# A change to a kernel

A Trainium2 kernel in raw Bass. Each change is traced through the code before it is run; then its result is given, and at the end why.

## The inputs

From the reference program:

~~~python
D_MODEL = 2048
BATCH = 1
SEQ = 512
DEPTH = 1
GRID_W = 64
ROPE_THETA = 10000.0
Q_BLOCK = 128
EPS = 1e-6
HEAD_DIM = 128
HA = 8
HKV = 2
G_A = HA // HKV
HB = 8
QK_NOPE = 128
QK_ROPE = 64
V_DIM = 128
KV_RANK = 512
QK_B = QK_NOPE + QK_ROPE
W_QA = HA * HEAD_DIM
W_KA = HKV * HEAD_DIM
W_VA = HKV * HEAD_DIM
W_QB = HB * QK_B
W_CKV = KV_RANK
W_KPE = QK_ROPE
W_IN = W_QA + W_KA + W_VA + W_QB + W_CKV + W_KPE
MIX_A = HA * HEAD_DIM
MIX_B = HB * V_DIM
MIX_W = MIX_A + MIX_B
D_FF = 4 * D_MODEL
N_MOD = 6
kernel_name = "hybrid_gqa_mla_axialrope_block"
_drawn_inputs = setup_inputs
def setup_inputs(seed: int = 0) -> dict:
    key = jax.random.key(seed)
    ks = jax.random.split(key, 20)
    f = jnp.float32
    def w(k, shape, fan_in):
        return jax.random.normal(k, shape, f) * (fan_in ** -0.5)
    def gain(k, shape):
        return 1.0 + 0.05 * jax.random.normal(k, shape, f)
    L = DEPTH
    return {
        "x": jax.random.normal(ks[0], (BATCH, SEQ, D_MODEL), f),
        "c": jax.random.normal(ks[1], (BATCH, D_MODEL), f),
        "w_ada": w(ks[2], (L, D_MODEL, N_MOD * D_MODEL), D_MODEL),
        "b_ada": 0.02 * jax.random.normal(ks[3], (L, N_MOD * D_MODEL), f),
        "g_pre_attn": gain(ks[4], (L, D_MODEL)),
        "w_in": w(ks[5], (L, D_MODEL, W_IN), D_MODEL),
        "g_q_a": gain(ks[6], (L, HEAD_DIM)),
        "g_k_a": gain(ks[7], (L, HEAD_DIM)),
        "g_ckv": gain(ks[8], (L, KV_RANK)),
        "w_kv_b": w(ks[9], (L, KV_RANK, HB * (QK_NOPE + V_DIM)), KV_RANK),
        "g_out_a": gain(ks[10], (L, MIX_A)),
        "g_out_b": gain(ks[11], (L, MIX_B)),
        "w_out": w(ks[12], (L, MIX_W, D_MODEL), MIX_W),
        "g_post_attn": gain(ks[13], (L, D_MODEL)),
        "g_pre_mlp": gain(ks[14], (L, D_MODEL)),
        "w_mlp_in": w(ks[15], (L, D_MODEL, D_FF), D_MODEL),
        "w_mlp_out": w(ks[16], (L, D_FF, D_MODEL), D_FF),
        "g_post_mlp": gain(ks[17], (L, D_MODEL)),
    }
def setup_inputs(seed=0):
    import zlib
    import numpy as np
    out = dict(_drawn_inputs(seed))
    spreads = {}
    factors = {'g_pre_attn': 7.518,
     'g_q_a': 8.0,
     'g_k_a': 8.0,
     'g_ckv': 3.505,
     'g_out_a': 3.224,
     'g_out_b': 3.352}
    for name, (base, spread) in spreads.items():
        noise = np.random.default_rng([zlib.crc32(name.encode()), seed]).standard_normal(out[name].shape)
        drawn = base * np.exp(spread * noise) if base else spread * noise
        out[name] = __import__('jax').numpy.asarray(drawn.astype(out[name].dtype))
    for name, factor in factors.items():
        out[name] = (out[name] * factor).astype(out[name].dtype)
    return out
~~~

## The kernel

This version passes the check below. Parts that the changes do not touch are left out, as marked.

~~~python
import math
from contextlib import ExitStack
import numpy as np
import concourse.bass as bass
from concourse import mybir
F32, F32R = mybir.dt.float32, mybir.dt.float32r
ACT, ALU, AX = mybir.ActivationFunctionType, mybir.AluOpType, mybir.AxisListType
P = 128
T = 512
NT = T // P
D = 2048
KD = D // P
COLS = 512
NB = D // COLS
QROWS = 2
RING = 4
HEADS = 8
RANK = 512
KR = RANK // P
ROPE_B = 64
D_FF = 4 * D
GROUPS = 8
FCH = D_FF // GROUPS // P
EPS = 1e-6
SCALE_A = 1.0 / math.sqrt(128)
SCALE_B = 1.0 / math.sqrt(128 + ROPE_B)
# ... lines 27 to 35 stand in the diff
def w_after(c):
    return {1: 0, 3: 1, 5: 2, 6: 3} if c < NB else {1: 0, 3: 1, 5: 2}
# ... lines 38 to 45 left out
    after = [u for u, w in w_after(c).items() if w == i][0]
# ... lines 47 to 49 left out
PROJ_RAW = phase_raw(MODS) + 3
PROJ_W = start_n(MODS, 0)
PROJ_BLOCKS = 4
def has_third(b, j):
    return b in (1, PROJ_BLOCKS) or j < 4
def proj_raw(b, j):
    return PROJ_RAW + sum(2 + has_third(c, i) for c in range(1, b + 1) for i in range(UNITS_D) if c < b or i < j)
KV_RAW = proj_raw(PROJ_BLOCKS + 1, 0)
KV_W = PROJ_W + PROJ_BLOCKS * UNITS_D
# ... lines 59 to 84 left out
class At:
    depth = RING
    def __init__(self, const, i=None, per=0):
        assert per % RING == 0
        self.const, self.i, self.per = const, i, per
    def slot(self):
        return self.const % RING
    def count(self, times=1, more=0, each=1):
# ... lines 93 to 103 stand in the diff
    def step(self, instruction):
        instruction.then_inc(self.sem, 1)
        self.n += 1
        self.engine.wait_ge(self.sem, self.loop + self.n)
    def enter(self, i, per):
        self.loop, self.at, self.per = i * per, self.n, per
# ... lines 110 to 112 left out
def build(nc, a, out, x1_dram, y_dram):
    with ExitStack() as ctx:
        sem = lambda name: ctx.enter_context(nc.semaphore(name))
        base, KB = 16512, 1024
        room = ctx.enter_context(nc.sbuf_tensor("room", [P, 53000], F32))
        def sb(name, kb, shape, dtype=F32):
            size = int(np.prod(shape)) * 4
            assert int(kb * KB) + size <= 53000 * 4, name
            return nc.alloc_sbuf_tensor_at(name, [P] + list(shape), dtype, offset=base + int(kb * KB))
# ... lines 122 to 127 left out
        ident = small("ident", [P])
        rot = small("rot", [P])
        ones = small("ones", [P])
# ... lines 131 to 138 left out
        mod_m = small("mod_m", [2 * KD])
# ... lines 140 to 151 left out
        hi = [sb(f"hi{i}", 20 + 4 * i, [QROWS, COLS], F32R) for i in range(RING)]
        lo = [sb(f"lo{i}", 36 + 4 * i, [QROWS, COLS], F32R) for i in range(RING)]
        x_tok = [sb(f"x_tok{t}", at, [D]) for t, at in enumerate((148, 156, 180, 116))]
# ... lines 155 to 161 stand in the diff
        for name, at in (("q", 100), ("qr", 178)):
            stage[name] = (sb(f"{name}_hi", at, [2, T], F32R), sb(f"{name}_lo", at + 4, [2, T], F32R))
        o_hi, o_lo = sb("o_hi", 52, [KD, T], F32R), sb("o_lo", 84, [KD, T], F32R)
        h2_hi, h2_lo = sb("h2_hi", 52, [KD, T], F32R), sb("h2_lo", 84, [KD, T], F32R)
        x_t = sb("x_t", 116, [KD, T])
# ... lines 167 to 179 stand in the diff
        q_park = sb("q_park", 156, [4, T])
        mod_acc = [sb(f"mod_acc{i}", at, [HALF]) for i, at in enumerate((180, 152, 180, 180))]
# ... lines 182 to 186 left out
        tok = sb("tok", 194, [NT, COLS])
# ... lines 188 to 190 left out
        c_hi, c_lo = sb("c_hi", 186, [KR, T], F32R), sb("c_lo", 148, [KR, T], F32R)
# ... lines 192 to 214 left out
        psum = ctx.enter_context(nc.psum_tensor("bank", [P, 8, COLS], F32))
        bank = [psum[:, i, :] for i in range(8)]
        sets = (bank[0:4], bank[4:8])
# ... lines 218 to 228 left out
        x_d = a["x"].rearrange("b (t p) d -> (b t) p d", p=P)
# ... lines 230 to 235 left out
        raw_used, hi_ready, w_used = sems("raw_used hi_ready w_used")
        dve_own, pool_own = sems("dve_own pool_own")
        x_landed = [sem(f"x_landed{i}") for i in range(NT)]
        vec_landed, const_landed, tab_landed, ones_ready = sems("vec_landed const_landed tab_landed ones_ready")
        vec_turned, vec_ready, exp_c = sems("vec_turned vec_ready exp_c")
        half_summed, heads_out, bias_added = sems("half_summed heads_out bias_added")
        x_sq, x_var, x_sqrt, x_normed, x_turned, x_t_ready = sems("x_sq x_var x_sqrt x_normed x_turned x_t_ready")
        mod_summed, mod_reduced, mod_read = sems("mod_summed mod_reduced mod_read")
        cols_ready, h_hi_ready, h_ready = sems("cols_ready h_hi_ready h_ready")
        copied, c_sq, var_ready, sqrt_ready, rstd_ready = sems("copied c_sq var_ready sqrt_ready rstd_ready")
        tok_ready, turned, turned_out = sems("tok_ready turned turned_out")
        kr_copied, kr_turned, kr_sum, kr_hi_done, kr_ready = sems("kr_copied kr_turned kr_sum kr_hi_done kr_ready")
        c_hi_done, c_ready, kg_hi_done, kg_ready = sems("c_hi_done c_ready kg_hi_done kg_ready")
        q_hi_done, k_hi_done, qk_ready, v_hi_done, v_ready = sems("q_hi_done k_hi_done qk_ready v_hi_done v_ready")
        s_done, nb_ready, exp_done, rt_ready, p_act_ready, p_dve_ready = sems("s_done nb_ready exp_done rt_ready p_act_ready p_dve_ready")
        p_turned, pt_hi_done, pt_done, pv_done, o_done = sems("p_turned pt_hi_done pt_done pv_done o_done")
        sq_ready, sq_reduced, r_var, r_sqrt, r_ready = sems("sq_ready sq_reduced r_var r_sqrt r_ready")
        o_hi_done, o_ready, a_out, b_tile, b_sum, z_done, row_done = sems("o_hi_done o_ready a_out b_tile b_sum z_done row_done")
# ... lines 254 to 272 left out
        TURNS = [4, 4, 4, 2, 4]
# ... lines 274 to 279 stand in the diff
        def at_out(n, j):
            r = 3 * j if j < 4 else 2 * j + 4
            if isinstance(n, int):
                return At(OUT_RAW + OUT_RAW_N * n + r), At(OUT_W + OUT_W_N * n + j)
            return At(OUT_RAW + r, n, OUT_RAW_N), At(OUT_W + j, n, OUT_W_N)
# ... lines 285 to 293 left out
        def gate_units(g, j):
# ... lines 295 to 299 left out
            ks = [g * 2 + i // 2] + ([2 * (GROUPS - 1) + i // 2] if first else [])
# ... lines 301 to 323 left out
        def _(sp):
# ... lines 325 to 342 left out
            def start_weights(c, i):
# ... lines 344 to 351 left out
                sp.wait_ge(raw_used, at.count(1, 1 - at.depth))
                for to, width, cols in parts:
                    dst = raw[at.slot()][:].rearrange("p q n -> p (q n)")[:, to:to + 4 * width].rearrange("p (q n) -> p q n", q=4)
# ... lines 355 to 360 stand in the diff
            for i in range(3):
# ... lines 362 to 368 stand in the diff
                            sp.dma_start(raw[at.slot()][:, q, :].rearrange("p (h e) -> p h e", h=HEADS),
                                         q_b[j, :, q, :, P:P + ROPE_B]).then_inc(raw_landed[at.slot()], 16)
# ... lines 371 to 488 left out
            for t in range(NT):
                for half in range(2):
                    sp.wait_ge(out_ready, 4 * t + 2 * half + 2)
                    cols = slice(half * D // 2, (half + 1) * D // 2)
                    sp.dma_start(out_d[t][:, cols], x1_back[t][:, cols]).then_inc(out_saved, 16)
            sp.wait_ge(out_saved, 16 * 2 * NT)
        landings = [0] * START_RING
        landed_at = {}
        twice = [start_w(c, i) for c in range(NB) for i in range(3)] + [start_w(c, 2) for c in range(NB, MODS)]
# ... lines 498 to 504 stand in the diff
            if at.const < OUT_RAW:
                assert at.i is None
                value = landed_at[at.const]
            else:
                slot = at.slot()
# ... lines 510 to 512 left out
            engine.wait_ge(raw_landed[at.slot()], value)
        @block.scalar
        def _(act):
            def split_hi(r, w, pairs=None):
                wait_raw(act, r)
                if w.i is not None or w.const >= RING:
                    act.wait_ge(w_used, w.count(1, 1 - RING))
                for dst, src in (pairs or [(hi[w.slot()][:], raw[r.slot()][:])]):
# ... lines 521 to 529 stand in the diff
                act.wait_ge(x_var, t + 1)
                nc.scalar.activation(stat_s[:, t, 0:1], stat_v[:, t, 0:1], ACT.Sqrt).then_inc(x_sqrt, 1)
            for t in range(NT):
                act.wait_ge(x_landed[t], 16)
# ... lines 534 to 543 left out
            def start_w_hi(c, i):
                at, w = StartAt(start_w(c, i)), At(start_n(c, i))
                flat = lambda x: x[:].rearrange("p q n -> p (q n)")
                dst, src = flat(hi[w.slot()]), flat(raw[at.slot()])
                if c < NB:
                    n = HALF if i < 3 else COLS
                    split_hi(at, w, [(dst[:, 0:n], src[:, 0:n])])
                elif i < 2:
                    split_hi(at, w)
                else:
                    dup = dst[:, 0:COLS].rearrange("p (k m e) -> p k m e", k=4, m=2)
                    one = src[:, 0:4 * ROPE_B].rearrange("p (k e) -> p k e", k=4)
                    split_hi(at, w, [(dup[:, :, m, :], one) for m in range(2)] + [(dst[:, COLS:HALF], src[:, 4 * ROPE_B:4 * ROPE_B + COLS])])
            def start_h(c):
                act.wait_ge(cols_ready, c + 1)
                if c >= NB:
                    act.wait_ge(w_used, start_n(c - NB, 3) + 1)
                for j in range(4):
# ... lines 562 to 567 stand in the diff
                            ins = nc.scalar.activation(dst, x_at(k), ACT.Copy, scale=g)
                        else:
                            ins = nc.scalar.activation(dst, x_at(k), ACT.Identity, scale=g, bias=b)
                    ins.then_inc(h_hi_ready, 1)
# ... lines 572 to 580 stand in the diff
            for c in range(1, NB):
# ... lines 582 to 594 left out
            for c in range(NB + 1, MODS):
                start_w_hi(c, 0)
                start_h(c)
# ... lines 598 to 604 stand in the diff
                    act.dma_start(rot[:], a["rot"]).then_inc(tab_landed, 16)
                    act.dma_start(tab_t[:], a["tab_t"]).then_inc(tab_landed, 16)
                    act.dma_start(tab_a[:], a["tab_a"]).then_inc(tab_landed, 16)
# ... lines 608 to 619 stand in the diff
                elif b <= 4:
                    for t in range(NT):
                        nc.scalar.activation(tok[:, t, :], s[t][:], ACT.Copy).then_inc(copied, 1)
                elif b <= 6:
                    for n in range(4):
                        nc.scalar.activation(k_nope[:, 4 * (b - 5) + n, :], s[n][:], ACT.Copy).then_inc(copied, 1)
                else:
                    for t in range(NT):
                        dst = v_lat[:, t, 4 * (b - 7):4 * (b - 7) + 4, :].rearrange("p h e -> p (h e)")
                        nc.scalar.activation(dst, s[t][:], ACT.Copy).then_inc(copied, 1)
            def turned_copy(b):
                for n in range(TURNS[b]):
                    act.wait_ge(turned, TURNS_SUM[b] + n + 1)
                    src = sets[b % 2][n][:]
                    if b == 0:
                        k = 3 * KD + 2 * HEADS + n
                        nc.scalar.activation(ckv[:, n, :], src, ACT.Copy, scale=gains[:, k:k + 1]).then_inc(turned_out, 1)
                    elif b == 3:
                        nc.scalar.activation(k_gqa[:, n, :], src, ACT.Copy).then_inc(turned_out, 1)
                    else:
# ... lines 640 to 646 stand in the diff
                    split_hi(*proj_at(b, j))
                    if b == 1 and j == 0:
                        act.wait_ge(w_used, PROJ_W)
                        nc.scalar.activation(tmp[0][:], bank[4][:], ACT.Copy).then_inc(kr_copied, 1)
                        nc.scalar.activation(q_o[:, HEADS + QH, :], bank[5][:], ACT.Copy, scale=SCALE_B).then_inc(heads_out, 1)
# ... lines 652 to 663 left out
                    if j == 5 and b == 1:
                        act.wait_ge(rstd_ready, 1)
                        for t in range(NT):
                            nc.scalar.activation(tok[:, t, :], sets[0][t][:], ACT.Copy, scale=rstd[:, t, 0:1]).then_inc(copied, 1)
                    if j == 7 and b == 1:
# ... lines 669 to 678 stand in the diff
                    act.wait_ge(s_done, H * 4 - 4)
                if grp:
                    act.wait_ge(bias_added, QH)
                nc.scalar.activation(flat(stage["q"][0][:, bass.ds(h & 1, 1), :]), flat(q_o[:, bass.ds(h + grp * HEADS, 1), :]), ACT.Copy).then_inc(q_hi_done, 1)
            def stage_k(h, pair=None):
                if pair is not None:
                    nc.scalar.activation(flat(stage["qr"][0][:, bass.ds(pair & 1, 1), :]), flat(q_rot[:, bass.ds(pair, 1), :]), ACT.Copy)
                nc.scalar.activation(flat(stage["k"][0][:, bass.ds(h & 1, 1), :]), flat(k_nope[:, bass.ds(h, 1), :]), ACT.Copy).then_inc(k_hi_done, 1)
            def values_hi(dst, g):
# ... lines 688 to 693 stand in the diff
                    b = 4 + (j - 3) // 2
                    act.wait_ge(w_used, KV_W if b == 4 else KV_W + 2 * (b - 4))
                    if b == 4:
                        act.wait_ge(turned, TURNS_SUM[4])
                    copy_out(b)
                if j == 6:
                    act.wait_ge(mod_read, MODS + 2)
# ... lines 701 to 703 left out
                if j == 4:
                    nc.scalar.activation(kg_hi[:], k_gqa[:], ACT.Copy).then_inc(kg_hi_done, 1)
# ... lines 706 to 710 left out
            values_hi(vg1, 1)
# ... lines 712 to 722 stand in the diff
            def stage_values(h):
                nc.scalar.activation(stage["v"][0][:].rearrange("p (c e) -> p c e", c=NT), v_lat[:, :, bass.ds(h, 1), :].rearrange("p t a e -> p t (a e)"),
                                     ACT.Copy).then_inc(v_hi_done, 1)
            def exp(t, H):
                act.wait_ge(nb_ready, H * 4 + (t + 1))
                nc.scalar.activation(prob[:, t, :], bank[t][:], ACT.Exp, bias=top[:, t:t + 1], accum_out=total[:, t:t + 1]).then_inc(exp_done, 1)
# ... lines 729 to 739 left out
            def attend(cur, nxt, after, pair=None):
# ... lines 741 to 759 left out
                if nxt:
                    exp(1, nxt[2])
                    normalise(0, nxt[2])
                    exp(2, nxt[2])
                    normalise(1, nxt[2])
# ... lines 765 to 777 stand in the diff
            attend(A(HEADS - 2), A(HEADS - 1), B(0), 0)
            attend(A(HEADS - 1), B(0), B(1))
            with act.Fori(0, HEADS // 2 - 1) as p:
# ... lines 781 to 787 stand in the diff
            act.wait_ge(s_done, 4 * 2 * HEADS)
            act.wait_ge(pt_done, 4 * 2 * HEADS)
            for k in range(KD):
                if k == KD - 1:
                    act.wait_ge(o_done, 2 * HEADS)
                nc.scalar.activation(o_hi[:, k, :], q_o[:, k, :], ACT.Copy, scale=gains[:, 3 * KD + k:3 * KD + k + 1]).then_inc(o_hi_done, 1)
# ... lines 794 to 935 left out
        def _(dve):
            own = Chain(dve, dve_own)
            tt, ts, stt = nc.vector.tensor_tensor, nc.vector.tensor_scalar, nc.vector.scalar_tensor_tensor
            def split_lo(r, w, pairs=None):
                dve.wait_ge(hi_ready, w.count(1, 1))
                for dst, src, high in (pairs or [(lo[w.slot()][:], raw[r.slot()][:], hi[w.slot()][:])]):
                    ins = tt(dst, src, high.bitcast(F32), ALU.subtract)
                ins.then_inc(raw_used, 1)
# ... lines 944 to 998 left out
            def columns(c):
                dve.wait_ge(mod_reduced, c + 1)
                src, cb = bank[7][:, 4 * (c % 2):4 * (c % 2) + 4], c % NB
                if c < NB:
                    own.step(tt(gsc_a[:, cb, :], src, bias[:, KD + 4 * cb:KD + 4 * cb + 4], ALU.add))
                    dve.sem_inc(mod_read, 1)
                    stt(gsc_a[:, cb, :], gsc_a[:, cb, :], 1.0, gains[:, KD + 4 * cb:KD + 4 * cb + 4], ALU.add, ALU.mult).then_inc(cols_ready, 1)
                else:
                    own.step(tt(shf_a[:, cb, :], src, bias[:, 4 * cb:4 * cb + 4], ALU.add))
                    dve.sem_inc(mod_read, 1)
                    dve.sem_inc(cols_ready, 1)
# ... lines 1010 to 1027 left out
            def x_scale(t):
                dve.wait_ge(x_sqrt, t + 1)
                own.step(nc.vector.reciprocal(rstd[:, t, 0:1], stat_s[:, t, 0:1]))
                ts(x_tok[t][:], x_tok[t][:], rstd[:, t, 0:1], None, ALU.mult).then_inc(x_normed, 1)
            def norm_x(u):
                if u % 2:
                    t = u // 2
                    dve.wait_ge(x_sq, t + 1)
                    ts(stat_v[:, t, 0:1], stat[:, t, 0:1], 1.0 / D, EPS, ALU.mult, ALU.add).then_inc(x_var, 1)
                    if t:
# ... lines 1038 to 1044 stand in the diff
                    if u in w_after(s - 1):
                        start_w_lo(s - 1, w_after(s - 1)[u])
                return at
            for s in range(MODS):
# ... lines 1049 to 1054 stand in the diff
            h_low(4 * MODS - 3)
            start_w_lo(MODS - 1, 1)
            h_low(4 * MODS - 2)
# ... lines 1058 to 1079 left out
            def add_bias(at, k):
# ... lines 1081 to 1087 left out
                ins.then_inc(raw_used, 1)
                dve.wait_ge(raw_used, at.count(1, 1))
# ... lines 1090 to 1096 stand in the diff
                        nc.vector.tensor_copy(mod_m[:, 0:8], sets[0][0][:, 0:8]).then_inc(mod_read, 1)
                    if b < PROJ_BLOCKS:
                        modulate_wide(at.plus(1), UNITS_D * ((b - 1) % 2) + j, mod_acc[(b - 1) // 2][:], b % 2 == 1 and j == 0)
# ... lines 1100 to 1189 left out
            def modulate_out(n, j, at=None):
                at = at or at_out(n, j)[0]
                if j >= 4:
                    modulate_wide(at.plus(1), n * 4 + (j - 4), mod_acc[3][:], False)
                    return
                acc = ga_acc[:, bass.ds(n & 1, 1), :].rearrange("p a n -> p (a n)") if not isinstance(n, int) else ga_acc[:, n & 1, :]
                for m in range(2):
                    modulate(at.plus(1 + m), 2 * j + m, acc)
                if j == 3:
                    dve.sem_inc(ga_summed, 1)
            def out_units(n, js):
                for j in js:
                    split_lo(*at_out(n, j))
                    modulate_out(n, j)
            def next_out_units(n):
                for j in range(4):
                    r = at_out(n, j)[0].plus(OUT_RAW_N)
                    split_lo(r, at_out(n, j)[1].plus(OUT_W_N))
                    if j == 2:
                        combine(n)
# ... lines 1210 to 1219 stand in the diff
                cut = lambda x: x.rearrange("p (c e) -> p c e", c=NT)
                tt(cut(stage["v"][1][:]), src.rearrange("p t a e -> p t (a e)"), cut(stage["v"][0][:].bitcast(F32)), ALU.subtract).then_inc(v_ready, 1)
# ... lines 1222 to 1224 left out
            def invert(t, H):
                dve.wait_ge(exp_done, H * 4 + (t + 1))
# ... lines 1227 to 1236 left out
            def attend(cur, nxt, after, pair=None):
# ... lines 1238 to 1259 left out
                if nxt:
                    if cur[0] or not after or after[0]:
                        row_max(2, nxt[2])
                        invert(1, nxt[2])
                        row_max(3, nxt[2])
                    invert(2, nxt[2])
# ... lines 1266 to 1278 stand in the diff
                attend(A(h), A(h + 1), A(h + 2))
# ... lines 1280 to 1282 left out
            with dve.Fori(0, HEADS // 2 - 1) as p:
                own.enter(p, 4)
                attend(B(2 * p), B(2 * p + 1), B(2 * p + 2), p + 1)
# ... lines 1286 to 1292 stand in the diff
            own.step(nc.vector.memset(mod_acc[3][:], 0.0))
            for k in range(KD):
                dve.wait_ge(o_hi_done, k + 1)
                stt(o_lo[:, k, :], q_o[:, k, :], gains[:, 3 * KD + k:3 * KD + k + 1], o_hi[:, k, :].bitcast(F32), ALU.mult, ALU.subtract).then_inc(o_ready, 1)
            dve.wait_ge(sq_reduced, 1)
            own.step(ts(stat_v[:, 0:2, :], bank[7][:, 16:24].rearrange("p (g t) -> p g t", g=2), 1.0 / (HEADS * P), EPS, ALU.mult, ALU.add))
            dve.sem_inc(r_var, 1)
# ... lines 1300 to 1555 left out
        def _(pe):
            mm = nc.tensor.matmul
            def unit_tokens(w, acc, act_hi, act_lo, k0, first, last):
# ... lines 1559 to 1567 left out
            def unit_columns(w, acc, act_hi, act_lo, k0, first, last):
# ... lines 1569 to 1576 left out
                ins.then_inc(w_used, 1)
            pe.wait_ge(const_landed, 16)
            pe.wait_ge(vec_landed, 16 * 7)
# ... lines 1580 to 1589 stand in the diff
                if s:
                    pe.wait_ge(mod_read, s)
                for j in range(4):
                    for m in range(2):
                        c = 4 * (s % 2) + j
                        ins = mm(bank[7][:, c:c + 1], sum_at(s, m)[:, j * P:(j + 1) * P], ones[:, 0:1], start=m == 0, stop=m == 1)
                ins.then_inc(mod_reduced, 1)
# ... lines 1597 to 1615 left out
            def rotary_unit(cb):
                c = NB + cb
                pe.wait_ge(raw_used, start_w(c, 2) + 1)
                s = At(start_n(c, 2)).slot()
                for kk in range(4):
                    k = 4 * cb + kk
                    for m in range(2):
                        wh, wl = (x[s][:].rearrange("p q n -> p (q n)")[:, m * COLS + kk * P:m * COLS + (kk + 1) * P] for x in (hi, lo))
                        mm(bank[4 + m][:], wh, h_hi[:, k, :], start=k == 0, stop=False)
                        mm(bank[4 + m][:], wh, h_lo[:, k, :], start=False, stop=False)
# ... lines 1626 to 1656 stand in the diff
                    pe.wait_ge(heads_out, 4)
                latent_unit(cb, 0)
                latent_unit(cb, 1)
                if cb < NB - 1:
                    reduce_start(NB + 1 + cb)
                if cb == 0:
                    pe.wait_ge(heads_out, 6)
# ... lines 1664 to 1674 left out
            for b in range(1, PROJ_BLOCKS + 1):
                for j in range(UNITS_D):
                    w = PROJ_W + UNITS_D * (b - 1) + j
                    pe.wait_ge(raw_used, proj_raw(b, j) + 1)
# ... lines 1679 to 1685 stand in the diff
                            pe.wait_ge(copied, 4 * (b - 1))
                            if b == 4:
                                pe.wait_ge(mod_read, MODS + 1)
                    unit_tokens(At(w), sets[b % 2], h_hi, h_lo, QROWS * j, j == 0, j == UNITS_D - 1)
                    if j == 4 and b == 1:
                        pe.wait_ge(tab_landed, 16 * 6)
                        pe.wait_ge(c_sq, 4)
                        pe.wait_ge(copied, 4)
# ... lines 1694 to 1700 left out
                    if j == 4 and b == 4:
# ... lines 1702 to 1707 left out
                        ins.then_inc(mod_reduced, 1)
                    if j == 6:
                        if b >= 3:
                            pe.wait_ge(mod_read, MODS + b - 2)
# ... lines 1712 to 1737 stand in the diff
                if t == 0:
                    pe.wait_ge(qk_ready, H + 1)
                one = lambda x, i: x[:, bass.ds(i, 1), :].rearrange("p a n -> p (a n)")
                cut = lambda x, i: x[:, i, t * P:(t + 1) * P]
                qh, ql = (cut(x, at % 2) for x in stage["q"])
                kh, kl = (one(x, at % 2 if grp else h // 4) for x in stage["k"])
                mm(bank[t][:], qh, kh, start=True, stop=False)
                mm(bank[t][:], qh, kl, start=False, stop=False)
                ins = mm(bank[t][:], ql, kh, start=False, stop=not grp)
                if grp:
                    rh, rl = (cut(x, at // 2 % 2) for x in stage["qr"])
                    krh, krl = (x[:, at % 2, :] for x in (kr_hi, kr_lo))
                    mm(bank[t][:], rh, krh, start=False, stop=False)
                    mm(bank[t][:], rh, krl, start=False, stop=False)
                    ins = mm(bank[t][:], rl, krh, start=False, stop=True)
                ins.then_inc(s_done, 1)
            def turn_probs(t, H):
# ... lines 1755 to 1763 left out
                for c in range(NT):
# ... lines 1765 to 1773 stand in the diff
                if nxt:
                    for t in range(1, NT):
# ... lines 1776 to 1781 stand in the diff
                    v = slice(c * P, (c + 1) * P)
                    mm(bank[6][:], vh[:, v], pt_hi[:, c, :], start=c == 0, stop=False)
                    mm(bank[6][:], vh[:, v], pt_lo[:, c, :], start=False, stop=False)
                    ins = mm(bank[6][:], vl[:, v], pt_hi[:, c, :], start=False, stop=c == NT - 1)
# ... lines 1786 to 1794 stand in the diff
            attend(HEADS - 1, (1, 0, HEADS, 0), vg1, 2)
# ... lines 1796 to 1945 left out
        def _(pool):
            own = Chain(pool, pool_own)
# ... lines 1948 to 1954 stand in the diff
            own.step(nc.gpsimd.memset(kr_lo[0:64, 1, :].bitcast(F32), 0.0))
            def add_squares(H, grp):
# ... lines 1957 to 1959 left out
                tt(sq_sum[:, grp, :], sq_sum[:, grp, :], sq[:], ALU.add).then_inc(sq_ready, 1)
            pool.wait_ge(mod_reduced, MODS + 3)
# ... lines 1962 to 2032 left out
~~~

## The check

Each version is built for the chip and then run in the instruction-level simulator with its race detector on. The run must end, and the outputs must be finite and agree with the reference within bounds. A version can fail by a data race, a semaphore race, a deadlock, NaN or inf, wrong values, a read of memory that it has not written, or a refusal by the build. The simulator fills memory that was never written with NaN and refuses most reads of bytes that still belong to an earlier tile.

## Change 1, to the kernel above

~~~diff
--- before.py
+++ after.py
@@ -27,9 +27,8 @@
 SH_A, SC_A, GT_A, SH_M, SC_M, GT_M = [i * D for i in range(6)]
 UNITS_D = KD // QROWS
 TURN_BANK = (4, 5, 7, 4)
-X_BANKS = (0, 1, 2, 3, 4, 5, 6, 3, 4, 5, 6, 7, 4, 5, 6, 7)
-ROT_BANKS = (4, 5, 7, 6)
-START_RING = 2 * RING
+X_BANKS = (0, 1, 2, 3, 4, 5, 6, 7, 4, 5, 6, 7, 4, 5, 6, 7)
+START_RING, PROJ_RING = 2 * RING, 6
 HALF = 2 * COLS
 QH = 7
 MODS = 2 * NB
@@ -93,11 +92,15 @@
         fixed = times * (self.const // each) + more
         return fixed if self.i is None else self.i * (times * self.per // each) + fixed
     def plus(self, n):
-        return At(self.const + n, self.i, self.per)
+        return type(self)(self.const + n, self.i, self.per)
 class StartAt(At):
     depth = START_RING
     def slot(self):
         return (self.const - PROJ_RAW) % START_RING
+class ProjAt(At):
+    depth = PROJ_RING
+    def slot(self):
+        return (self.const - PROJ_RAW) % PROJ_RING
 class Chain:
     def __init__(self, engine, sem):
         self.engine, self.sem, self.n, self.loop = engine, sem, 0, 0
@@ -155,7 +158,7 @@
         h_hi, h_lo = sb("h_hi", 52, [KD, T], F32R), sb("h_lo", 84, [KD, T], F32R)
         prob = sb("prob", 52, [NT, T])
         kg_hi, kg_lo = sb("kg_hi", 60, [2, T], F32R), sb("kg_lo", 64, [2, T], F32R)
-        vg1 = (sb("vg1_hi", 156, [T], F32R), sb("vg1_lo", 158, [T], F32R))
+        vg1 = (sb("vg1_hi", 164, [T], F32R), sb("vg1_lo", 166, [T], F32R))
         k_nope = sb("k_nope", 68, [HEADS, T])
         v_lat = sb("v_lat", 84, [NT, HEADS, P])
         stage = {"v": (sb("v_hi", 108, [T], F32R), sb("v_lo", 110, [T], F32R)), "k": (kg_hi, kg_lo)}
@@ -167,13 +170,13 @@
         x_at = lambda k: x_t[:, KD - 1 - k, :]
         q_o = sb("q_o", 116, [2 * HEADS, T])
         z_tok = sb("z_tok", 116, [NT, D])
-        q_rot = sb("q_rot", 148, [HEADS // 2, T])
-        k_gqa = sb("k_gqa", 156, [2, T])
-        v_gqa = sb("v_gqa", 160, [NT, 2, P])
-        kr_hi, kr_lo = sb("kr_hi", 164, [2, T], F32R), sb("kr_lo", 168, [2, T], F32R)
+        q_rot = sb("q_rot", 168, [HEADS // 2, T])
+        k_gqa = sb("k_gqa", 164, [2, T])
+        v_gqa = sb("v_gqa", 168, [NT, 2, P])
+        kr_hi, kr_lo = sb("kr_hi", 156, [2, T], F32R), sb("kr_lo", 160, [2, T], F32R)
         ckv = sb("ckv", 172, [KR, T])
-        sq = sb("sq", 172, [T])
-        sq_sum = sb("sq_sum", 174, [2, T])
+        sq = sb("sq", 176, [T])
+        sq_sum = sb("sq_sum", 112, [2, T])
         x_res = sb("x_res", 148, [NT, D])
         start_acc = [sb(f"start_acc{i}", at, [COLS]) for i, at in enumerate((188, 190, 192, 202, 148, 150, 152, 154))]
         sum_at = lambda s, q: start_acc[(4 if s >= 2 else 0) + 2 * (s % 2) + q]
@@ -274,6 +277,8 @@
         STATS = {1: 1, 2: 4, 3: 4, 4: 2}
         TURNS_SUM = [int(np.sum(TURNS[:b])) for b in range(len(TURNS) + 1)]
         w_q = a["w_in"].rearrange("l (k p) n -> (l k) p n", p=P)[:, :, Q_B:Q_B + 192 * HEADS].rearrange("k p (h e) -> k p h e", h=HEADS)
+        def raw_at(b, j):
+            return (ProjAt if b < PROJ_BLOCKS else At)(proj_raw(b, j))
         def bias_row(b, j):
             return {1: 0, 2: UNITS_D, 3: UNITS_D + 4}[b] + j
         block = ctx.enter_context(nc.Block())
@@ -355,6 +360,8 @@
                     sp.dma_start(dst, w_in4[c % NB, :, :, cols]).then_inc(raw_landed[at.slot()], 16)
             for s in range(MODS):
                 for u in range(UNITS_D):
+                    if s == 0 and u % 2 == 0:
+                        sp.dma_start(x_tok[u // 2][:], x_d[u // 2]).then_inc(x_landed[u // 2], 16)
                     load(StartAt(start_mod(s, u)), w_ada[u, :, :, (SC_A if s < NB else SH_A) + COLS * (s % NB):][:, :, 0:COLS])
                     if s and u in w_after(s - 1):
                         start_weights(s - 1, w_after(s - 1)[u])
@@ -362,7 +369,7 @@
                 start_weights(MODS - 1, i)
             for b in range(1, PROJ_BLOCKS + 1):
                 for j in range(UNITS_D):
-                    at = At(proj_raw(b, j))
+                    at = raw_at(b, j)
                     if PROJ[b] == "rot":
                         sp.wait_ge(raw_used, at.count(1, 1 - RING))
                         for q in range(QROWS):
@@ -498,7 +505,7 @@
         twice += [proj_raw(PROJ_BLOCKS, j) for j in range(UNITS_D)] + [KV_RAW + 2 * j for j in range(KV_UNITS)]
         for r in range(OUT_RAW):
             two = r in twice
-            slot = (StartAt if r < PROJ_RAW else At)(r).slot()
+            slot = (StartAt if r < PROJ_RAW else ProjAt if r < proj_raw(PROJ_BLOCKS, 0) else At)(r).slot()
             landings[slot] += 32 if two else 16
             landed_at[r] = landings[slot]
         def wait_raw(engine, at):
@@ -521,9 +528,7 @@
                     ins = nc.scalar.activation(dst, src, ACT.Copy)
                 ins.then_inc(hi_ready, 1)
             def proj_at(b, j):
-                return At(proj_raw(b, j)), At(PROJ_W + UNITS_D * (b - 1) + j)
-            for t in range(NT):
-                act.dma_start(x_tok[t][:], x_d[t]).then_inc(x_landed[t], 16)
+                return raw_at(b, j), At(PROJ_W + UNITS_D * (b - 1) + j)
             act.wait_ge(vec_ready, 2)
             nc.scalar.activation(silu_t[:], gains[:, 0:KD], ACT.Exp, scale=-1.0).then_inc(exp_c, 1)
             def x_root(t):
@@ -562,6 +567,8 @@
                     n, k = 4 * c + j, (4 * c + j) % KD
                     if n >= 4:
                         act.wait_ge(h_ready, n - 3)
+                    if c < NB:
+                        act.wait_ge(x_t_ready, n + 1)
                     g, b = gsc_a[:, c % NB, j:j + 1], shf_a[:, c % NB, j:j + 1]
                     for dst in (h_f32[j][:], h_hi[:, k, :]):
                         if c < NB:
@@ -572,9 +579,9 @@
             def head_park(h, dst):
                 act.wait_ge(w_used, start_n(NB - 1, h // 2) + 1)
                 nc.scalar.activation(dst, bank[h][:], ACT.Copy, scale=SCALE_B).then_inc(heads_out, 1)
+            start_w_hi(0, 0)
             x_copies(0)
             start_h(0)
-            start_w_hi(0, 0)
             for i in range(1, 4):
                 x_copies(i)
                 start_w_hi(0, i)
@@ -598,7 +605,7 @@
                 if c == NB + 1:
                     act.wait_ge(h_hi_ready, KD + 8)
                     act.wait_ge(heads_out, 4)
-                    nc.scalar.activation(q_o[:, HEADS:HEADS + 4, :], q_park[:], ACT.Copy)
+                    nc.scalar.activation(q_o[:, HEADS:HEADS + 4, :], q_park[:], ACT.Copy).then_inc(heads_out, 1)
                 start_w_hi(c, 1)
                 start_w_hi(c, 2)
                 if c == NB + 1:
@@ -608,12 +615,13 @@
                     act.dma_start(tab_b[:], a["tab_b"]).then_inc(tab_landed, 16)
                     act.dma_start(g_q[:], a["g_q_a"].partition_broadcast(P)[:, 0, :]).then_inc(tab_landed, 16)
                     act.dma_start(g_k[:], a["g_k_a"].partition_broadcast(P)[:, 0, :]).then_inc(tab_landed, 16)
-            def copy_out(b):
-                s = sets[b % 2]
+            def copy_out(b, s=None):
+                s = s or sets[b % 2]
                 if b == 0:
                     for t in range(NT):
                         nc.scalar.activation(tok[:, t, :], s[t][:], ACT.Square, accum_out=stat[:, t, 0:1]).then_inc(c_sq, 1)
                 elif b == 3:
+                    act.wait_ge(raw_used, proj_raw(PROJ_BLOCKS, 0))
                     for t in range(NT):
                         nc.scalar.activation(tok[:, t, 0:2 * P], s[t][:, 0:2 * P], ACT.Copy)
                         nc.scalar.activation(v_gqa[:, t, :, :].rearrange("p g e -> p (g e)"), s[t][:, 2 * P:4 * P], ACT.Copy).then_inc(copied, 1)
@@ -640,7 +648,7 @@
                         nc.scalar.activation(q_o[:, 4 * (b - 1) + n, :], src, ACT.Copy, scale=SCALE_A).then_inc(turned_out, 1)
             def rot_copy(n):
                 act.wait_ge(turned, TURNS_SUM[4] + n + 1)
-                nc.scalar.activation(q_rot[:, n, :], bank[ROT_BANKS[n]][:], ACT.Copy, scale=SCALE_B).then_inc(turned_out, 1)
+                nc.scalar.activation(q_rot[:, n, :], bank[n][:], ACT.Copy, scale=SCALE_B).then_inc(turned_out, 1)
             roots = 0
             for b in range(1, PROJ_BLOCKS + 1):
                 for j in range(UNITS_D):
@@ -669,10 +677,6 @@
                         act.wait_ge(kr_sum, 1)
                         nc.scalar.activation(kr_hi[0:64, 0, :], tmp[0][0:64, :], ACT.Copy)
                         nc.scalar.activation(kr_hi[64:128, 1, :], tmp[0][64:128, :], ACT.Copy).then_inc(kr_hi_done, 1)
-            act.wait_ge(turned_out, TURNS_SUM[1])
-            act.wait_ge(tok_ready, 4 * 3)
-            for k in range(KR):
-                nc.scalar.activation(c_hi[:, k, :], ckv[:, k, :], ACT.Copy).then_inc(c_hi_done, 1)
             flat = lambda x: x.rearrange("p a n -> p (a n)")
             def stage_q(grp, h, H):
                 if not isinstance(H, int) or H >= 2:
@@ -688,6 +692,11 @@
                 nc.scalar.activation(dst[0][:].rearrange("p (c e) -> p c e", c=NT), v_gqa[:, :, g, :], ACT.Copy).then_inc(v_hi_done, 1)
             for j in range(KV_UNITS):
                 split_hi(At(KV_RAW + 2 * j), At(KV_W + j))
+                if j == 0:
+                    act.wait_ge(turned_out, TURNS_SUM[1])
+                    act.wait_ge(tok_ready, 4 * 3)
+                    for k in range(KR):
+                        nc.scalar.activation(c_hi[:, k, :], ckv[:, k, :], ACT.Copy).then_inc(c_hi_done, 1)
                 if j == 2:
                     turned_copy(3)
                 if j % 2 and j >= 3:
@@ -712,11 +721,10 @@
             split_hi(*at_out(0, 0))
             act.wait_ge(w_used, KV_W + 6)
             copy_out(7)
+            act.wait_ge(v_ready, 2)
+            for n in range(4):
+                rot_copy(n)
             split_hi(*at_out(0, 1))
-            split_hi(*at_out(0, 2))
-            act.wait_ge(w_used, KV_W + 8)
-            copy_out(8)
-            split_hi(*at_out(0, 3))
             def out_his(n, js):
                 for j in js:
                     split_hi(*at_out(n, j))
@@ -765,13 +773,12 @@
                     exp(NT - 1, nxt[2])
             A = lambda h: (0, h, h)
             B = lambda h: (1, h, h + HEADS)
-            for n in range(3):
-                rot_copy(n)
             for t in range(NT):
                 exp(t, 0)
                 if 0 < t < 3:
                     normalise(t - 1, 0)
-            rot_copy(3)
+            act.wait_ge(w_used, KV_W + 8)
+            copy_out(8, sets[1])
             attend(A(0), A(1), A(2))
             with act.Fori(1, HEADS - 2) as h:
                 attend(A(h), A(h + 1), A(h + 2))
@@ -781,7 +788,9 @@
                 attend(B(2 * p), B(2 * p + 1), B(2 * p + 2), p + 1)
                 attend(B(2 * p + 1), B(2 * p + 2), B(2 * p + 3))
             attend(B(HEADS - 2), B(HEADS - 1), None)
+            split_hi(*at_out(0, 2))
             attend(B(HEADS - 1), None, None)
+            split_hi(*at_out(0, 3))
             act.wait_ge(pv_done, 2 * HEADS)
             head_out(2 * HEADS)
             head_squares(2 * HEADS)
@@ -1038,7 +1047,7 @@
                         x_scale(t - 1)
             def between(s):
                 def at(u):
-                    if u == 0:
+                    if u == 1 and s > 1:
                         columns(s - 1)
                     if u in (2, 3, 4, 5):
                         h_low(4 * (s - 1) + u - 2)
@@ -1049,6 +1058,7 @@
                 modulate_start(s, between(s) if s else norm_x)
                 if s == 0:
                     x_scale(NT - 1)
+                    columns(0)
             columns(MODS - 1)
             start_w_lo(MODS - 1, 0)
             h_low(4 * MODS - 4)
@@ -1090,7 +1100,7 @@
             for b in range(1, PROJ_BLOCKS + 1):
                 heads = {2: 4, 3: 4, 4: 2}.get(b)
                 for j in range(UNITS_D):
-                    at = At(proj_raw(b, j))
+                    at = raw_at(b, j)
                     split_lo(at, At(PROJ_W + UNITS_D * (b - 1) + j))
                     if j == 0 and b == 4:
                         dve.wait_ge(mod_reduced, MODS + 1)
@@ -1210,10 +1220,6 @@
                     modulate_out(n + 1, j, r)
             values_lo(vg1, 1, 2)
             out_units(0, range(2))
-            dve.wait_ge(mod_reduced, MODS + 3)
-            own.step(nc.vector.tensor_copy(mod_m[:, 16:24], bank[6][:, 0:8]))
-            dve.sem_inc(mod_read, 1)
-            out_units(0, range(2, 3))
             def stage_values(h, H):
                 dve.wait_ge(v_hi_done, H - (HEADS - 3))
                 src = v_lat[:, :, bass.ds(h, 1), :]
@@ -1266,13 +1272,14 @@
                     invert(NT - 1, nxt[2])
             A = lambda h: (0, h, h)
             B = lambda h: (1, h, h + HEADS)
-            split_lo(*at_out(0, 3))
             for t in range(NT):
                 row_max(t, 0)
                 if t:
                     invert(t - 1, 0)
             invert(NT - 1, 0)
-            modulate_out(0, 3)
+            dve.wait_ge(mod_reduced, MODS + 3)
+            own.step(nc.vector.tensor_copy(mod_m[:, 16:24], bank[6][:, 0:8]))
+            dve.sem_inc(mod_read, 1)
             attend(A(0), A(1), A(2))
             with dve.Fori(1, HEADS - 2) as h:
                 own.enter(h - 1, 2)
@@ -1286,7 +1293,9 @@
                 attend(B(2 * p + 1), B(2 * p + 2), B(2 * p + 3))
             own.leave(HEADS // 2 - 1)
             attend(B(HEADS - 2), B(HEADS - 1), None)
+            out_units(0, range(2, 3))
             attend(B(HEADS - 1), None, None)
+            out_units(0, range(3, 4))
             own.step(tt(gsc_m[:], mod_m[:, 0:KD], bias[:, SC_M // P:SC_M // P + KD], ALU.add))
             own.step(stt(gsc_m[:], gsc_m[:], 1.0, gains[:, 2 * KD:3 * KD], ALU.add, ALU.mult))
             tt(shf_m[:, 0:8], mod_m[:, KD:KD + 8], bias[:, SH_M // P:SH_M // P + 8], ALU.add)
@@ -1580,10 +1589,12 @@
             width = 3 * KD + 2 * HEADS + KR
             nc.tensor.transpose(bank[4][:, 0:width], vec_rows[0:width, 0, :], ident[0:width, 0:width]).then_inc(vec_turned, 1)
             nc.tensor.transpose(bank[5][:, 0:6 * KD], vec_rows[0:6 * KD, 1, :], ident[0:6 * KD, 0:6 * KD]).then_inc(vec_turned, 1)
-            def turn_x(cb):
-                for k in range(4 * cb, 4 * cb + 4):
+            def turn_x(k, t):
+                return nc.tensor.transpose(bank[X_BANKS[k]][:, t * P:(t + 1) * P], x_tok[t][:, k * P:(k + 1) * P], ident[:])
+            def turn_xs(ks):
+                for k in ks:
                     for t in range(NT):
-                        ins = nc.tensor.transpose(bank[X_BANKS[k]][:, t * P:(t + 1) * P], x_tok[t][:, k * P:(k + 1) * P], ident[:])
+                        ins = turn_x(k, t)
                     ins.then_inc(x_turned, 1)
             def reduce_start(s):
                 pe.wait_ge(mod_summed, s + 1)
@@ -1626,31 +1637,32 @@
                         ins = mm(bank[4 + m][:], wl, h_hi[:, k, :], start=False, stop=k == KD - 1)
                 ins.then_inc(w_used, 1)
             pe.wait_ge(vec_ready, 2)
-            pe.wait_ge(x_normed, NT)
-            turn_x(0)
-            pe.wait_ge(x_t_ready, 4)
-            turn_x(1)
             pe.wait_ge(ones_ready, 1)
-            reduce_start(0)
+            for t in range(NT):
+                if t == NT - 1:
+                    reduce_start(0)
+                pe.wait_ge(x_normed, t + 1)
+                for k in range(7):
+                    ins = turn_x(k, t)
+                    if t == NT - 1:
+                        ins.then_inc(x_turned, 1)
+            pe.wait_ge(mod_read, 1)
+            turn_xs([7])
             head_unit(0, 0)
             pe.wait_ge(x_t_ready, 8)
-            pe.wait_ge(mod_read, 1)
-            turn_x(2)
+            turn_xs(range(8, 12))
             head_unit(0, 1)
             pe.wait_ge(x_t_ready, 12)
-            turn_x(3)
+            turn_xs(range(12, KD))
             pe.wait_ge(x_t_ready, KD)
+            reduce_start(1)
             head_unit(0, 2)
-            reduce_start(1)
             head_unit(0, 3)
             for cb in range(1, NB):
                 head_unit(cb, 0)
                 head_unit(cb, 1)
-                if cb == NB - 1:
-                    reduce_start(NB)
+                reduce_start(cb + 1)
                 head_unit(cb, 2)
-                if cb < NB - 1:
-                    reduce_start(cb + 1)
                 head_unit(cb, 3)
             for cb in range(NB):
                 if cb == 0:
@@ -1679,7 +1691,7 @@
                     if j == 0:
                         if b == 1:
                             pe.wait_ge(kr_copied, 1)
-                            pe.wait_ge(heads_out, HEADS)
+                            pe.wait_ge(heads_out, HEADS + 1)
                             pe.wait_ge(mod_read, MODS)
                         else:
                             pe.wait_ge(turned_out, TURNS_SUM[b - 1])
@@ -1712,26 +1724,26 @@
                         turn(b - 1)
             def turn_rot(n):
                 for t in range(NT):
-                    ins = nc.tensor.transpose(bank[ROT_BANKS[n]][:, t * P:(t + 1) * P], tok[:, t, n * P:(n + 1) * P], ident[:])
+                    ins = nc.tensor.transpose(bank[n][:, t * P:(t + 1) * P], tok[:, t, n * P:(n + 1) * P], ident[:])
                 ins.then_inc(turned, 1)
-            for i, b in enumerate((5, 6, 7, 8)):
+            def latent_out(b, j, s):
+                pe.wait_ge(raw_used, KV_RAW + 2 * (2 * (b - 5) + j) + 1)
+                unit = unit_columns if b < 7 else unit_tokens
+                unit(At(KV_W + 2 * (b - 5) + j), s, c_hi, c_lo, 2 * j, j == 0, j == 1)
+            for b in (5, 6, 7):
                 pe.wait_ge(copied, 4 * (b - 1))
                 if b == 5:
                     pe.wait_ge(turned_out, TURNS_SUM[4])
                     pe.wait_ge(c_ready, KR)
                 for j in range(2):
-                    pe.wait_ge(raw_used, KV_RAW + 2 * (2 * i + j) + 1)
-                    unit = unit_columns if b < 7 else unit_tokens
-                    unit(At(KV_W + 2 * i + j), sets[b % 2], c_hi, c_lo, 2 * j, j == 0, j == 1)
-            pe.wait_ge(mod_summed, MODS + 3)
+                    latent_out(b, j, sets[b % 2])
+            pe.wait_ge(tok_ready, 4 * 4)
+            pe.wait_ge(copied, 4 * 7)
+            for n in range(4):
+                turn_rot(n)
             pe.wait_ge(copied, 4 * 8)
-            for n in range(8):
-                ins = mm(bank[6][:, n:n + 1], mod_acc[2][:, n * P:(n + 1) * P], ones[:, 0:1], start=True, stop=True)
-            ins.then_inc(mod_reduced, 1)
-            pe.wait_ge(tok_ready, 4 * 4)
-            for n in range(3):
-                turn_rot(n)
-            pe.wait_ge(copied, 4 * 9)
+            latent_out(8, 0, sets[1])
+            pe.wait_ge(turned_out, TURNS_SUM[5])
             pe.wait_ge(kr_ready, 1)
             pe.wait_ge(kg_ready, 1)
             def scores(grp, h, H, t, at):
@@ -1765,9 +1777,17 @@
                     ins = nc.tensor.transpose(bank[TURN_BANK[t]][:, c * P:(c + 1) * P], prob[:, t, c * P:(c + 1) * P], ident[:])
                 ins.then_inc(p_turned, 1)
             def attend(H, nxt, values, values_n):
+                if H == 0:
+                    pe.wait_ge(exp_done, 1)
+                    scores(*nxt[0:3], 0, nxt[3])
+                    pe.wait_ge(mod_summed, MODS + 3)
+                    pe.wait_ge(copied, 4 * 9)
+                    for n in range(8):
+                        ins = mm(bank[6][:, n:n + 1], mod_acc[2][:, n * P:(n + 1) * P], ones[:, 0:1], start=True, stop=True)
+                    ins.then_inc(mod_reduced, 1)
                 turn_probs(0, H)
                 turn_probs(1, H)
-                if nxt:
+                if H and nxt:
                     scores(*nxt[0:3], 0, nxt[3])
                 turn_probs(2, H)
                 turn_probs(3, H)
@@ -1776,6 +1796,8 @@
                         scores(*nxt[0:3], t, nxt[3])
                 pe.wait_ge(pt_done, H * 4 + 4)
                 pe.wait_ge(v_ready, values_n)
+                if H == 0:
+                    pe.wait_ge(mod_read, MODS + 3)
                 pe.wait_ge(o_done, H)
                 vh, vl = values
                 for c in range(NT):
@@ -1786,9 +1808,7 @@
                 ins.then_inc(pv_done, 1)
             for t in range(NT):
                 scores(0, 0, 0, t, 0)
-            pe.wait_ge(mod_read, MODS + 3)
-            turn_rot(3)
-            pe.wait_ge(turned_out, TURNS_SUM[5])
+            latent_out(8, 1, sets[1])
             vg0 = stage["v"]
             for h in range(HEADS - 1):
                 attend(h, (0, h + 1, h + 1, h + 1), *((vg0, 1) if h < HEADS // 2 else (vg1, 2)))
@@ -1948,7 +1968,7 @@
             tt = nc.gpsimd.tensor_tensor
             nc.gpsimd.memset(ones[:], 1.0).then_inc(ones_ready, 1)
             pool.wait_ge(ones_ready, 1)
-            pool.wait_ge(raw_used, PROJ_RAW)
+            pool.wait_ge(heads_out, HEADS)
             own.step(nc.gpsimd.memset(kr_hi[64:128, 0, :].bitcast(F32), 0.0))
             own.step(nc.gpsimd.memset(kr_hi[0:64, 1, :].bitcast(F32), 0.0))
             own.step(nc.gpsimd.memset(kr_lo[64:128, 0, :].bitcast(F32), 0.0))
~~~

### Trace

1. Diff order.
- X_BANKS[7] becomes bank 7, ROT_BANKS goes, PROJ_RING is 6.
- `ProjAt` slots raw units of blocks 1 to 3 modulo 6; `raw_at` selects it.
- SBUF moves (KiB): vg1 164, q_rot 168, k_gqa 164, v_gqa 168, kr_hi/lo 156/160, sq 176, sq_sum 112.
- SP, not ACT, loads x_tok.
- `landed_at` follows the new slots.
- ACT: start_w_hi(0, 0) goes first, start_h gains an x_t_ready wait, the q_park copy increments heads_out, copy_out(3) waits on raw_used, c_hi, rot_copy, copy_out(8) and split_hi(at_out(0, 2..3)) move.
- DVE: columns, the mod_m copy and out units 2 and 3 move.
- PE: x turns and reductions are reordered, turn_rot uses banks 0 to 3, latent block 8 is split, and the bank 6 reduction moves into attend H=0.
- Pool waits on heads_out.

2. Do the rings join safely? The printed schedule gives phases of 8, then four of 12, then three of 11, and 3 more: PROJ_RAW = 92. Blocks 1 to 3 hold 24 + 20 + 20 = 64 units, so block 4 begins at 156. Unit 92 takes slot 0, last used by unit 84, and its wait covers units through 86. In block 3 the last four units (152 to 155) sit at offsets 60 to 63, slots 0 to 3. Unit 156 takes slot 156 % 4 = 0, and `at.count(1, 1 - RING)` = 153 covers unit 152. Unit 157 matches 153, and so on. The join is exact, and `landed_at` uses the same three classes.

3. Does the new start order deadlock? PE turns x_tok 0 to 2 into banks 0 to 6, then reduce_start(0) waits on mod_summed 1. DVE reaches that in modulate_start(0), whose norm_x calls scale tiles 0 to 2. DVE then scales tile 3 and waits in columns(0) for mod_reduced 1, which PE has already issued before waiting on x_normed 4. Bank 7's turn waits `mod_read, 1`. No cycle. Later, reduce_start(cb + 1) needs phase cb + 1, which includes start_w_lo(cb, 3). Its four weights fill the four w slots, and those need only block cb-1 used, which PE did earlier.

4. Pool memsets of kr at 156 to 164 lie over q_park (156 to 164). heads_out gets 7 parks and the q_park copy before the bank 5 copy, which comes in projection b=1. `pool.wait_ge(heads_out, HEADS)` therefore implies the q_park read. PE's b=1 wait of HEADS + 1 = 9 counts the bank 5 copy.

5. q_rot covers 168 to 176, over v_gqa (168 to 172) and half of ckv (172 to 180). `act.wait_ge(v_ready, 2)` follows both reads of v_gqa by values_lo; PE's latent blocks waited c_ready KR, and ACT's copy_out(7) waits for those blocks, so ckv is dead. vg1 still covers k_gqa as before the move; the lines just before values_hi(vg1, 1) are left out.

6. PE's latent 8 goes to banks 4 to 7 after copied 32. With the extra four rstd copies, block b ends at 4(b + 1), so 32 is block 7, the last user of those banks, and 28 frees banks 0 to 3 for turn_rot. In attend H=0, exp_done 1 frees bank 0, and copied 36 frees banks 4 to 7 before bank 6 and the turns are written. ACT's copy_out(8) waits for w_used KV_W + 8, which PE issues through latent_out(8, 1) before attend. DVE waits for mod_reduced MODS + 3 only after its row_max and invert of head 0. The early score needs qk_ready 2: stage_q's guard `H >= 2` fits heads 0 and 1 being staged beforehand, though the call lines are left out.

7. sq_sum at 112 has shape [2, T], 4096 bytes: group 0 at 112 to 114 KiB, group 1 at 114 to 116. h_lo and o_lo both start at 84 with [KD, T], 32 KiB, so each ends at 116. h_lo is dead by attention. Pool's first wait before this stage is mod_reduced MODS + 3, after the projections. stage v ends at 112 and v_lat at 100, so nothing else intrudes during attention.

8. What of o_lo? Its row k lies at 84 + 2k, so row 14 is exactly sq_sum group 0 and row 15 is group 1. Formerly sq_sum at 174 to 178 was outside it. DVE writes
`dve.wait_ge(o_hi_done, k + 1)` then `stt(o_lo[:, k, :], ...)`
for all 16 rows, and only afterwards runs `dve.wait_ge(sq_reduced, 1)`. That wait marks the end of the reduction of sq_sum (bank 7 columns 16 to 24, over both groups).

9. Could another wait order the reduction before row 14? ACT's order is split_hi, attend(B(7)), split_hi, wait pv_done 16, head_out(16), head_squares(16), wait s_done 64 and pt_done 64, then o_hi rows. Row 15 adds only o_done 16. pv_done orders the PV reads of stage v, hence rows 12 and 13 are covered; s_done and pt_done concern scores and probabilities. None of these is PE's reading of `sq_sum`.

10. DVE's own printed lines before the loop: out_units(0, 2), attend, out_units(0, 3), the gsc_m and shf_m steps, memset of mod_acc[3]. split_lo waits for hi_ready from an ACT split issued before the final pv_done wait. The `own.step` calls wait on DVE itself. No sq_ready or sq_reduced appears. head_squares' body is left out; it may wait for an earlier sq to be consumed.

11. In time, sixteen ACT copies of 512 elements likely leave room for PE to finish, so values may come out right. The Trainium skill's overview says engines run in parallel and synchronize only through semaphores, so likely timing is no order. DVE's write of row 14 against PE's read of group 0, and row 15 against PE's read of group 1, are unordered.

12. The rings, bank moves and waits in steps 2 to 6 close or rest on unseen lines. The fault met is the overlap of o_lo rows 14 and 15 with sq_sum, with sq_reduced awaited only after the writes. The race detector should report it regardless of values. The forecast is a data race; the remaining doubt is a hidden wait in head_squares.

Verdict before the run: it fails with a data race (chance of passing: 22 in 100).

### Result

The version failed with a data race.

~~~text
RaceCondition: Single-core race (core 0)
WRITE(o_lo_109) without proper synchronization with prior op READ(sq_sum_122) which is PE instruction #2555, but this WRITE is only synchronized with PE instructions through #2554.
Prior Instruction I-9328 :  PE Matmult wait:S[pt_done]>=64 out=[dt.float32@bank_set+3600:[[4096, 128], [1, 1]]] in=[dt.float32@ones_51_set:[[128, 128], [1, 1]], dt.float32@sq_sum_122_set:[[1024, 128], [1, 128]]] start_tensor_calc=True stop_tensor_calc=True tile_size=(128, 128) tile_position=(0, 0) 
Current Instruction I-4868 : DVE TensorScalarPtr wait:S[o_hi_done]>=15 out=[dt.float32r@o_lo_109_set+7168:[[8192, 128], [1, 512]]] in=[dt.float32@q_o_113_set+7168:[[8192, 128], [1, 512]], dt.float32@gains_52_set+62:[[68, 128], [1, 1]], dt.float32@o_hi_108_set+7168:[[8192, 128], [1, 512]]] op0=AluOpType.mult reverse0=False op1=AluOpType.subtract reverse1=False apply_transpose=False is_tensor_scalar_addr=False is_scalar_tensor_tensor=True is_tensor_tensor_scan=False negate_second_output=False  update:S[o_ready]++1
~~~

## Trying a fix

Step 8 found it. `o_lo_109_set+7168` is 14 × 512, row 14; PE #2555 reads `sq_sum` group 0 into bank 7 column 16 (3600 = 7 × 512 + 16). The repair must put `sq_reduced` before row 14, which also covers row 15 over group 1.

~~~diff
--- before.py
+++ after.py
@@ -1303,6 +1303,7 @@
             for k in range(KD):
                 dve.wait_ge(o_hi_done, k + 1)
+                if k == KD - 2:
+                    dve.wait_ge(sq_reduced, 1)
                 stt(o_lo[:, k, :], q_o[:, k, :], gains[:, 3 * KD + k:3 * KD + k + 1], o_hi[:, k, :].bitcast(F32), ALU.mult, ALU.subtract).then_inc(o_ready, 1)
-            dve.wait_ge(sq_reduced, 1)
             own.step(ts(stat_v[:, 0:2, :], bank[7][:, 16:24].rearrange("p (g t) -> p g t", g=2), 1.0 / (HEADS * P), EPS, ALU.mult, ALU.add))
             dve.sem_inc(r_var, 1)
~~~

The moved wait puts rows 14 and 15 after the reduction and, through it, likely after Pool's last addition; the bank 7 read still follows it in DVE order. The new risk is a deadlock if PE's left-out code waits for `o_ready` above 14 before reducing. PE #2555 follows #2554 directly, so the reduction likely comes first. A second fault in the left-out output stage, such as the `x_res` loads over the moved tiles, could still show. Chance of passing: 75 in 100.

The patched version passed the check.

The pass confirms that `sq_reduced` can be awaited before row 14 without a deadlock; the patched version was not run on a chip. The patch cures the fault and keeps the whole change. It gives up the overlap of rows 14 and 15 with the reduction. "The repair must put `sq_reduced` before row 14" is too strong: moving `sq_sum` out of 112–116 to free bytes would mend it too. The forecast's order inside PE's left-out code was a guess.

## Why change 1 failed

The rule, from the code and message: a write over bytes that another engine reads needs a wait implying that the read is done. The Trainium skill's overview says engines run in parallel and synchronize only through semaphores, so a chip has the hazard too: an early write would spoil the sums of squares. Wrong values on a chip: not run. Before the change, `sq_sum` at 174–178 KiB lay outside `o_lo`, so a wait after the loop was enough.

The trace in hindsight. The forecast was right, by the reported cause. Step 8 decided it by placing rows 14 and 15 on `sq_sum`; steps 9 and 10 showed that no printed wait orders the write after the reduction. The doubt about a wait hidden in `head_squares` is settled for row 14 against PE's read of group 0: the message finds none. The row 15 pair in step 11, with PE's read of group 1, goes unreported; in the patched version row 15 also comes after the wait for `sq_reduced`. Steps 4 to 6 rested partly on left-out lines (the parks, the code before `values_hi(vg1, 1)`, the `stage_q` calls); the pass of the patched version, which keeps those moves, shows no fault there in the simulator.

To carry over. When a buffer is moved into space whose old tenant is dead, list every later tensor over those bytes too, and check that its first write to those bytes is ordered after the moved buffer's last use of them; a wait placed after the writing loop orders nothing in the loop.
